# A change to a kernel

A Trainium2 kernel in raw Bass. Each change is traced through the code before it is run; then its result is given, and at the end why.

## The inputs

From the reference program:

~~~python
D_MODEL = 2048
BATCH = 1
SEQ = 256
DEPTH = 1
CHUNK = 64
HEAD_DIM = 64
N_HEADS_SWA = 16
N_KV_SWA = 4
N_HEADS_FOX = 16
WINDOW = 128
WINDOW_CHUNKS = WINDOW // CHUNK
Q_BLOCK = 128
ROPE_THETA = 10000.0
D_FF = 5632
CONV_W = 3
EPS = 1e-5
NEG_INF = -1e30
MIX_WIDTH = (N_HEADS_SWA + N_HEADS_FOX) * HEAD_DIM
SWA_Q = N_HEADS_SWA * HEAD_DIM
SWA_KV = N_KV_SWA * HEAD_DIM
FOX_W = N_HEADS_FOX * HEAD_DIM
IN_SPLITS = (SWA_Q, SWA_KV, SWA_KV, FOX_W, FOX_W, FOX_W, N_HEADS_FOX)
IN_WIDTH = SWA_Q + 2 * SWA_KV + 3 * FOX_W + N_HEADS_FOX
kernel_name = "hymba_swa_sink_fox_convffn"
_drawn_inputs = setup_inputs
def setup_inputs(seed: int = 0) -> dict:
    key = jax.random.key(seed)
    ks = jax.random.split(key, 14)
    f32 = jnp.float32
    x = jax.random.normal(ks[0], (BATCH, SEQ, D_MODEL), f32)
    norm_mix = 1.0 + 0.02 * jax.random.normal(ks[1], (DEPTH, D_MODEL), f32)
    w_in = jax.random.normal(ks[2], (DEPTH, D_MODEL, IN_WIDTH), f32) * D_MODEL ** -0.5
    sinks = 0.5 * jax.random.normal(ks[3], (DEPTH, N_HEADS_SWA), f32)
    b_f = jax.random.uniform(ks[4], (DEPTH, N_HEADS_FOX), f32, 1.0, 5.0)
    w_o = jax.random.normal(ks[5], (DEPTH, MIX_WIDTH, D_MODEL), f32) * MIX_WIDTH ** -0.5
    norm_ffn = 1.0 + 0.02 * jax.random.normal(ks[6], (DEPTH, D_MODEL), f32)
    w_up = jax.random.normal(ks[7], (DEPTH, D_MODEL, 2 * D_FF), f32) * D_MODEL ** -0.5
    conv_w = jax.random.normal(ks[8], (DEPTH, CONV_W, 2 * D_FF), f32) * CONV_W ** -0.5
    conv_b = 0.01 * jax.random.normal(ks[9], (DEPTH, 2 * D_FF), f32)
    w_down = jax.random.normal(ks[10], (DEPTH, D_FF, D_MODEL), f32) * D_FF ** -0.5
    norm_final = 1.0 + 0.02 * jax.random.normal(ks[11], (D_MODEL,), f32)
    return {"x": x, "norm_mix": norm_mix, "w_in": w_in, "sinks": sinks, "b_f": b_f,
            "w_o": w_o, "norm_ffn": norm_ffn, "w_up": w_up, "conv_w": conv_w,
            "conv_b": conv_b, "w_down": w_down, "norm_final": norm_final}
def setup_inputs(seed=0):
    import zlib
    import numpy as np
    out = dict(_drawn_inputs(seed))
    spreads = {}
    factors = {'norm_mix': 5.78, 'sinks': 8.0, 'norm_ffn': 3.85, 'conv_b': 8.0, 'norm_final': 2.909}
    for name, (base, spread) in spreads.items():
        noise = np.random.default_rng([zlib.crc32(name.encode()), seed]).standard_normal(out[name].shape)
        drawn = base * np.exp(spread * noise) if base else spread * noise
        out[name] = __import__('jax').numpy.asarray(drawn.astype(out[name].dtype))
    for name, factor in factors.items():
        out[name] = (out[name] * factor).astype(out[name].dtype)
    return out
~~~

## The kernel

This version passes the check below. Parts that the changes do not touch are left out, as marked.

~~~python
import numpy as np
import concourse.bass as bass
from concourse import mybir
from contextlib import ExitStack
F32 = mybir.dt.float32
R32 = mybir.dt.float32r
ALU = mybir.AluOpType
ACT = mybir.ActivationFunctionType
AX = mybir.AxisListType
P = 128
D = 2048
S = 256
KB = D // P
MT = S // P
HD = 64
NKV = 4
NH = 16
F = 5632
FB = F // P
EPS = 1e-5
QSCALE = HD ** -0.5
COL_QA, COL_KA, COL_VA = 0, 1024, 1280
COL_QF, COL_KF, COL_VF, COL_F = 1536, 2560, 3584, 4608
RING = 4
WARM = 9
WARM_AGAIN = 6
LEAD = 3
TILE = 1024
VA_COLS = 256 + NH
SLOT = 4 * VA_COLS
QUADS = 4
UP_PAIRS = FB // 4
QUAD_STEPS = 8
UP_DVE_STEPS = 10
GROUPS = D // 512
DOWN_TILES = FB // 2
T_QUAD = 8
QUAD_TILES = 16
VALUE_TILES = tuple(range(12, 16))
T_WO = T_QUAD + QUADS * QUAD_TILES
PAIRS = KB // 2
T_UP = T_WO + GROUPS * PAIRS
UP_TILES = 8
T_DOWN = T_UP + UP_PAIRS * 2 * UP_TILES
OUT_CUTS = (0, 512, 1024, 1536, D)
LAST = RING
SUM_KT = tuple(range(4, 14))
PLAIN_KT = tuple(kt for kt in range(DOWN_TILES) if kt not in SUM_KT)
SUMS_AFTER = ((9, 10, 11, 13, 14, 15, 17, 18, 19, 20), (4, 5, 7, 8, 9, 10, 12, 13, 14, 15))
EXTRA = 2
COMBINE = {0: (0,), 1: (1, 2), 2: (3,), 3: (4,)}
A11, A21, A12, A22 = (0, 0), (0, 1), (1, 0), (1, 1)
S2, S4, S3, S1 = range(4)
def down_plan():
    plan = []
    for g in range(2):
        for i, (half, kt) in enumerate((half, kt) for half in range(2) for kt in PLAIN_KT):
            plan.append((g, "plain", half, kt))
            if i in SUMS_AFTER[g]:
                plan += [(g, "sums", part, SUM_KT[SUMS_AFTER[g].index(i)]) for part in range(4)]
    return plan
DOWN = down_plan()
DOWN_END = len(DOWN)
T_END = T_DOWN + DOWN_END
GROUP_END = [max(t for t, d in enumerate(DOWN) if d[0] == g) + 1 for g in range(2)]
SUMS_END = [max(t for t, d in enumerate(DOWN) if d[0] == g and d[1] == "sums") + 1 for g in range(2)]
def sums_index(t):
    return sum(1 for d in DOWN[:t] if d[1] == "sums" and d[2] == 0)
def raw_slot(t):
    return t % RING if t < 4 * RING else (t - 3 * RING) % (RING + EXTRA)
def raw_before(t):
    return [s for s in range(t) if raw_slot(s) == raw_slot(t)]
def slot_loads(t):
    slot = raw_slot(t)
    return (T_DOWN // RING * 16 + (32 if slot % 2 == 0 else 0) if slot < RING else 0) + 16 * (len(raw_before(t)) + 1)
TSUMS = 2 * len(SUM_KT)
TSUM_TURNS = TSUMS // 2
TURN_DMAS = 10
assert TSUMS % 2 == 0
def turn_tile(turn, k):
    first, last = T_WO - 10, T_DOWN - 2
    return first + (turn * TURN_DMAS + k) * (last - first) // (TSUM_TURNS * TURN_DMAS)
WO_ORDER = [(0, 0), (0, 1), (0, 2), (0, 4), (0, 5), (0, 6), (1, 0), (1, 1), (1, 2), (1, 4),
            (0, 3), (0, 7), (1, 5), (1, 6), (1, 3), (1, 7)] + [(n, p) for n in (2, 3) for p in range(PAIRS)]
WO_LAST = [max(s for s, (g, _) in enumerate(WO_ORDER) if g == n) for n in range(GROUPS)]
WO_FIRST = [min(s for s, (g, _) in enumerate(WO_ORDER) if g == n) for n in range(GROUPS)]
BLOCK = 32
SIDE = P // BLOCK
TURN_TILES = (5, 5, 5, 4)
SQUARES_DONE = SIDE * SIDE
PARTS_A, PARTS_F = 16 * SIDE * SIDE, 2 * 16 * SIDE * SIDE
WO_TILES = len(WO_ORDER)
MOVES = {0: (0, 5), 1: (5, 9), 2: (9, 13), 3: (13, SIDE * SIDE)}
SUMS_AHEAD = 6
def step_of(j, v, per, c):
    return j * (2 * per) + (v * per + c)
def squares_of(n, s):
    after = s - WO_LAST[n]
    if not 0 <= after < TURN_TILES[n]:
        return ()
    return range(after * SQUARES_DONE // TURN_TILES[n], (after + 1) * SQUARES_DONE // TURN_TILES[n])
NEXT = QUAD_TILES
PE_SCORES = 13
SOFTMAX = 14
DVE_NORM_A = 15
ACT_EXP = {15: 0, NEXT: 1}
DVE_NORM = {NEXT: 0, NEXT + 1: 1}
TURN_A = NEXT
TURN = {NEXT + 1: 0, NEXT + 2: 1}
OUT_A = TURN_A + LEAD + RING
OUT = {s + LEAD + RING: p for s, p in TURN.items()}
PE_VALUES = NEXT + 6
EVACUATE = NEXT + 7
JOIN_VALUES = NEXT + 2
BIAS = 10
PARTED = (0, 2)
class Steps:
    def __init__(self, eng, sem):
        self.eng, self.sem, self.base, self.k, self.i, self.per = eng, sem, 0, 0, 0, 0
    def loop(self, i, first, per):
        self.base, self.k = self.base + self.k - first * per, 0
        self.i, self.per = i, per
    def end(self, passes_end):
        assert self.k == self.per, f"steps per pass: {self.k}"
        self.base, self.k, self.i, self.per = self.base + passes_end * self.per, 0, 0, 0
    def done(self, ins):
        ins.then_inc(self.sem, 1)
        self.k += 1
    def wait(self):
        self.eng.wait_ge(self.sem, self.i * self.per + (self.base + self.k))
class Sbuf:
    def __init__(self, nc):
        self.nc, self.cursor = nc, (nc.sbuf_base + 63) // 64 * 64
    def offset(self, remainder):
        self.cursor += (remainder - self.cursor) % 512
    def place(self, name, shape, dt=F32):
        t = self.nc.alloc_sbuf_tensor_at(name, shape, dt, offset=self.cursor)
        self.cursor += (4 * int(np.prod(shape[1:])) + 31) // 32 * 32
        return t
def program(nc, x, norm_mix, w_in, sinks, b_f, w_o, norm_ffn, w_up, conv_w, conv_b, w_down, norm_final,
            ident_c, tri_c, mask_b_c, cos_c, sin_c, out):
    ctx = ExitStack()
    with ctx:
        sbuf = Sbuf(nc)
        sb = sbuf.place
        def ps(name, shape):
            return ctx.enter_context(nc.psum_tensor(name, shape, F32))
        def sem(name):
            return ctx.enter_context(nc.semaphore(name))
# ... lines 150 to 177 left out
        prob = sb("prob", [P, 3072])
        prob_t = sb("prob_t", [P, 2560])
        cos_r = sb("cos_r", [P, S])
        sin_r = sb("sin_r", [P, S])
# ... lines 182 to 205 left out
        sbuf.cursor = region_end
        moved = sb("moved", [P, 4, MT, SIDE, BLOCK])
        ub = sb("ub", [P, 4, S + 2])
        conv_o = sb("conv_o", [P, 2, 4, S])
# ... lines 210 to 275 left out
        t13_dram = nc.dram_tensor("t13_dram", (TSUMS, P, TILE), F32).ap()
        t42_dram = nc.dram_tensor("t42_dram", (TSUMS, P, TILE), F32).ap()
        nft_dram = nc.dram_tensor("nft_dram", (NH, S), F32).ap()
        r2_dram = nc.dram_tensor("r2_dram", (MT, SIDE, BLOCK), F32).ap()
# ... lines 280 to 283 left out
        def narrow(t, slot):
            return t[:, slot, 0:TILE].rearrange("p (c n) -> p c n", c=4)
        def wide(t, slot):
            return t[:, slot, 0:TILE].rearrange("p (c n) -> p c n", c=2)
        def down_raw(t):
            return raw[:, raw_slot(t)] if raw_slot(t) < RING else (raw_4, raw_5)[raw_slot(t) - RING]
        def act_both(k):
            return act_split[:, k].rearrange("p a n -> p (a n)")
        def side_by_side(slot):
            return split[:, slot].rearrange("p a n -> p (a n)")[:, 0:2 * TILE].rearrange("p (c a n) -> p c a n", c=4, a=2)
        def with_gates(t, slot):
            return t[:, slot].rearrange("p (c n) -> p c n", c=4)
        flat = prob[:]
        rows = flat[:, D:D + 5 * P].rearrange("p (j n) -> p j n", j=5)
        prob_a = flat[:, 0:1024].rearrange("p (i n) -> p i n", i=8)
        prob_f = flat[:, 1024:2560].rearrange("p (a b n) -> p a b n", a=2, b=2)
        turned_a = flat[:, 0:1024].rearrange("p (a h g x) -> p a h g x", a=SIDE, h=2, g=2)
        turned_f = flat[:, 1024:2560].rearrange("p (r a h t i) -> p r a h t i", r=2, a=SIDE, h=2, t=3)
        quarters = ((0, 8), (1024, 6), (1792, 6))
        y_turned = [flat[:, i * 1024:(i + 1) * 1024].rearrange("p (k n) -> p k n", k=4) for i in range(2)]
        vq = flat[:, 2688:2880].rearrange("p (k n) -> p k n", k=3)
        sc_a = sc_ps[:].rearrange("p h (i n) -> p (h i) n", i=4)
        eps = small[:, 0:1]
        ss1 = small[:, 2:4]
        root1 = small[:, 4:6]
        r1c = small[:, 6:8]
        ss3 = small[:, 8:16].rearrange("p (m g) -> p m g", m=2)
        part3 = small[:, 16:18]
        root3 = small[:, 18:20]
        r3 = small[:, 20:22]
        ss2 = small[:, 28:36].rearrange("p (m g) -> p m g", m=2)
        tot2 = small[:, 36:38]
        root2 = small[:, 38:40]
        r2_block, r2_rows = conv_o[:, 1, 0, 0:BLOCK], conv_o[:, 0, 0, 0:BLOCK]
        r2c = r2_block[:, 0:MT]
        g1 = cst[:, 0:KB]
        g2 = cst[:, KB:2 * KB]
        def tap(j, b, n=1):
            return cst[:, bass.ds(32 + 88 * j + b, n)]
        block = ctx.enter_context(nc.Block())
        @block.sync
        def _(sp):
            def load_x(c):
                for m in range(MT):
                    sp.dma_start(nat[:, m, c * 512:(c + 1) * 512],
                                 x[0, m * P:(m + 1) * P, c * 512:(c + 1) * 512]).then_inc(d_x[c], 16)
            def load(t, slot, dst, src):
                sp.wait_ge(lo_done, t - (RING - 1))
                sp.dma_start(dst, src).then_inc(d_w[slot], 16)
            def blocks_out(part, q, landed):
                c0, n = quarters[part]
                sp.wait_ge(pt_s, q * 3 + (part + 1))
                for a in range(SIDE):
                    for b in range(SIDE):
                        sp.dma_start(flat[b * BLOCK:(b + 1) * BLOCK, c0 + a * n * BLOCK:c0 + (a + 1) * n * BLOCK],
                                     prob_t[a * BLOCK:(a + 1) * BLOCK, c0 + b * n * BLOCK:c0 + (b + 1) * n * BLOCK]).then_inc(landed, 16)
            def attention(s, q):
                if s == OUT_A:
                    blocks_out(0, q, d_pa)
                if s in OUT:
                    blocks_out(1 + OUT[s], q, d_pf)
            def load_unit(j, n, col, attend):
                for kt in range(4):
                    load(j * QUAD_TILES + (T_QUAD + 4 * n + kt), kt, narrow(raw, kt), win[kt][:, :, bass.ds(col, 256)])
                    if attend:
                        attention(4 * n + kt + NEXT, j - 1)
            for kt in range(4):
                va_slot, ka_slot = 2 * kt % RING, (2 * kt + 1) % RING
                if kt == 0:
                    load_x(0)
                    sp.dma_start(rows[0:KB, 0], norm_mix.rearrange("a (b p) -> (a b) p", p=P)).then_inc(d_nrm, 16)
                if 2 * kt >= RING:
                    sp.wait_ge(lo_done, 2 * kt - (RING - 1))
                sp.dma_start(with_gates(raw, va_slot)[:, :, 0:256], win[kt][:, :, COL_VA:COL_VA + 256]).then_inc(d_w[va_slot], 16)
                sp.dma_start(with_gates(raw, va_slot)[:, :, 256:VA_COLS], win[kt][:, :, COL_F:COL_F + NH]).then_inc(d_w[va_slot], 16)
                if 2 * kt >= RING:
                    sp.wait_ge(lo_done, 2 * kt + 1 - (RING - 1))
                sp.dma_start(narrow(raw, ka_slot), win[kt][:, :, COL_KA:COL_KA + 256]).then_inc(d_w[ka_slot], 16)
                if kt < 3:
                    load_x(kt + 1)
            for dst, src in ((cos_t[:], cos_c), (sin_t[:], sin_c), (tri_f[:], tri_c), (mask_b[:], mask_b_c)):
                sp.dma_start(dst, src).then_inc(d_tab, 16)
            def quad(j, attend):
                for n, col in enumerate((COL_QA, COL_KF, COL_QF, COL_VF)):
                    load_unit(j, n, j * 256 + col, attend)
                    if n == 2:
                        sp.wait_ge(nft_out, 16)
                        sp.wait_ge(fcum_s, 1)
                        sp.wait_ge(trig_s, 2)
                        sp.dma_start(key_bias[:, bass.ds(j * 4, 4), P:384],
                                     nft_dram[bass.ds(j * 4, 4)].partition_broadcast(P)).then_inc(d_bias, 16)
            quad(0, False)
            with sp.Fori(1, QUADS) as j:
                quad(j, True)
            for s, (n, pair) in enumerate(WO_ORDER):
                load(T_WO + s, s % RING, wide(raw, s % RING), wo[pair][:, :, n * 512:(n + 1) * 512])
                attention(s + NEXT, QUADS - 1)
            with sp.Fori(0, UP_PAIRS) as j:
                for v in range(2):
                    for kt in range(UP_TILES):
                        load(step_of(j, v, UP_TILES, T_UP + kt), kt % RING, wide(raw, kt % RING),
                             wup[kt][:, :, bass.ds(j * 512 + v * F, 512)])
            for t, (g, kind, part, kt) in enumerate(DOWN):
                if t < RING:
                    sp.wait_ge(lo_done, T_DOWN + t - (RING - 1))
                elif raw_before(t):
                    sp.wait_ge(lo_done, T_DOWN + raw_before(t)[-1] + 1)
                else:
                    sp.wait_ge(glo_s, UP_PAIRS)
                dst = down_raw(t)[:, 0:TILE]
                if kind == "plain" or part == 0:
                    sp.dma_start(dst.rearrange("p (c n) -> p c n", c=2),
                                 wdn[kt][:, :, (2 * g + part) * 512:(2 * g + part + 1) * 512]).then_inc(d_w[raw_slot(t)], 16)
                elif part == 1:
                    sp.dma_start(dst[:, 512:TILE], wdn[kt][:, 1, (2 * g + 1) * 512:(2 * g + 2) * 512]).then_inc(d_w[raw_slot(t)], 16)
                else:
                    j = sums_index(t - part)
                    sp.wait_ge(tsum_s, j + 1)
                    sp.dma_start(dst, (t13_dram, t42_dram)[part - 2][j]).then_inc(d_w[raw_slot(t)], 16)
            for m in range(MT):
                for k in (1, 0, 2, 3):
                    if k == 0 and m == 1:
                        continue
                    if k == 0:
                        sp.wait_ge(fin_a, 1)
                    else:
                        sp.wait_ge(fin_d, 3 * m + k)
                    cols = slice(OUT_CUTS[k], OUT_CUTS[k + 1])
                    sp.dma_start(out[0, m * P:(m + 1) * P, cols], nat[:, m, cols]).then_inc(d_out, 16)
            sp.wait_ge(d_out, 128)
        @block.gpsimd
        def _(pool):
            pool.memset(ones[:], 1.0).then_inc(ones_s, 1)
            pool.wait_ge(d_x[1], 32)
            for j in range(3):
                pool.dma_start(rows[0:2 * FB, 1 + j], conv_w[0, j].rearrange("(b p) -> b p", p=P)).then_inc(d_cnv, 16)
            pool.dma_start(rows[0:2 * FB, 4], conv_b.rearrange("a (b p) -> (a b) p", p=P)).then_inc(d_cnv, 16)
            for dst, src in ((nsink[:, 0], sinks[0].partition_broadcast(P)), (nsink[:, 1], sinks[0].partition_broadcast(P)), (bf_b[:], b_f[0].partition_broadcast(P))):
                pool.dma_start(dst, src).then_inc(d_cst, 16)
            for c in range(4):
                pool.wait_ge(d_x[c], 32)
            def weights(j):
                g = j // len(SUM_KT)
                return wdn[SUM_KT[j % len(SUM_KT)]], slice(g * TILE, (g + 1) * TILE), slice(g * TILE + 512, (g + 1) * TILE)
            def one_at_a_time(turn, step, i):
                if 5 * turn + step > 0:
                    pool.wait_ge(t_done[i], 16 * (5 * turn + step))
                pool.wait_ge(mm_done, turn_tile(turn, 2 * step + i))
            def sums_ready(turn):
                for i in range(2):
                    pool.wait_ge(t_done[i], 16 * 5 * (turn + 1))
                    if 2 * turn + i > 0:
                        pool.wait_ge(tsum_s, 2 * turn + i)
                    pool.memset(small[:, 94:95], 0.0).then_inc(tsum_s, 1)
# ... lines 438 to 463 left out
            def copy_group_a(j):
                pool.tensor_copy(kq[:], kta[:, bass.ds(j, 1), :].rearrange("p a n -> p (a n)"))
                pool.tensor_copy(vq, va[:, :, bass.ds(j * HD, HD)])
                pool.tensor_copy(nsq[:].rearrange("p h g e -> p g e h"),
                                 nsink[:, :, bass.ds(j * 4, 4)].rearrange("p g (e h) -> p g e h", h=2)).then_inc(quad_s, 1)
# ... lines 469 to 486 left out
        def _(act):
            act.dma_start(ident[:], ident_c).then_inc(d_id, 16)
            act.dma_start(rows[KB:2 * KB, 0], norm_ffn.rearrange("a (b p) -> (a b) p", p=P)).then_inc(d_nrm, 16)
            st = Steps(act, act_step)
            def split_hi(t, slot, paired=False):
                act.wait_ge(d_w[slot], (t - slot) * (16 // RING) + (48 if slot % 2 == 0 else 16))
                act.wait_ge(mm_done, t - (RING - 1))
                if paired:
                    ins = act.activation(side_by_side(slot)[:, :, 0], narrow(raw, slot), ACT.Copy)
                else:
                    ins = act.activation(hi[:, slot, 0:TILE], raw[:, slot, 0:TILE], ACT.Copy)
                ins.then_inc(hi_done, 1)
            def split_hi_early(t):
                slot, n = t % RING, SLOT if t % 2 == 0 else TILE
                act.wait_ge(d_w[slot], (t // RING + 1) * (32 if t % 2 == 0 else 16))
                if t >= RING:
                    act.wait_ge(mm_done, t - (RING - 1))
                act.activation(hi[:, slot, 0:n], raw[:, slot, 0:n], ACT.Copy).then_inc(hi_done, 1)
            def split_hi_part(t, c):
                act.wait_ge(d_w[t], 32)
                ins = act.activation(with_gates(hi, t)[:, c], with_gates(raw, t)[:, c], ACT.Copy)
                ins.then_inc(hi_done if c == 3 else hi_part, 1)
            def input_hi(c):
                act.wait_ge(x_t, c // 2 + 1)
                act.activation(act_hi[:, c], x_banks[c][:, 0:S], ACT.Copy, scale=g1[:, c:c + 1]).then_inc(xhi, 1)
            def square(m):
                for c in range(4):
                    act.wait_ge(d_x[c], 32)
                if m > 0:
                    st.wait()
                st.done(act.activation(flat[:, 0:D], nat[:, m, :], ACT.Square, accum_out=ss1[:, m:m + 1]))
            act.wait_ge(cst_t, 1)
            act.activation(cst[:, 0:2 * KB], pj[:, 3, 0:2 * KB], ACT.Copy).then_inc(cst_c, 1)
# ... lines 520 to 541 left out
            def rope_swap(scale):
                part = rope_a[:].rearrange("p a n -> p (a n)")
                for o in range(0, P, 32):
                    i = o ^ 32
                    ins = act.activation(swap[o:o + 32].rearrange("p a n -> p (a n)"), part[i:i + 32], ACT.Copy, scale=scale)
                ins.then_inc(swap_s, 1)
            def cross_half(pair, dst):
                act.activation(dst[:], pj[:, 2 * pair:2 * pair + 2, S:2 * S], ACT.Copy).then_inc(half_s, 1)
            def values():
                act.activation(vf[:, 0], pj[:, 2, S:2 * S], ACT.Copy, scale=r1c[:, 0:1])
                act.activation(vf[:, 1], pj[:, 3, S:2 * S], ACT.Copy, scale=r1c[:, 1:2]).then_inc(evac_a, 1)
# ... lines 553 to 571 left out
            def attention(s, q):
                if s == SOFTMAX:
                    act.wait_ge(maxa_s, q + 1)
                    for i in range(8):
                        act.activation(prob_a[:, i], sc_a[:, i], ACT.Exp, bias=stat_a[:, 0, i:i + 1],
                                       accum_out=stat_a[:, 1, i:i + 1])
                    act.activation(stat_a[:, 3], stat_a[:, 2], ACT.Exp).then_inc(expa_s, 1)
                if s in ACT_EXP:
                    p = ACT_EXP[s]
                    act.wait_ge(negmax_s, q * 2 + (p + 1))
                    for t, (c0, c1) in enumerate(((0, 128), (128, 384))):
                        for h in range(2):
                            pr = prob_f[:, p, h, c0:c1]
                            ins = act.activation(pr, pr, ACT.Exp, bias=stat_f[:, p, 0, 2 * t + h:2 * t + h + 1],
                                                 accum_out=stat_f[:, p, 1, 2 * t + h:2 * t + h + 1])
                    ins.then_inc(exp_s, 1)
                if s == EVACUATE:
                    for n, chunk in enumerate((0, 8)):
                        act.wait_ge(pv_s, q * 2 + (n + 1))
                        act.activation(mix_hi[:, bass.ds(q * 2 + chunk, 2), :].rearrange("p a n -> p (a n)"), tr_ps[:, n],
                                       ACT.Copy).then_inc(mixhi_s, 1)
# ... lines 593 to 641 left out
            def y_squares(n):
                if n > 0:
                    act.wait_ge(ysq_s, MT * n)
                for m in range(MT):
                    act.wait_ge(y_s, 2 * n + m + 1)
                    act.activation(ysq[:, m], nat[:, m, n * 512:(n + 1) * 512], ACT.Square,
                                   accum_out=ss2[:, m, n:n + 1]).then_inc(ysq_s, 1)
            def y_hi_turned(n):
                act.wait_ge(yturn_s, n + 1)
                for b in range(4):
                    k = 4 * n + b
                    act.activation(act_hi[:, k], y_turned[n % 2][:, b], ACT.Copy, scale=g2[:, k:k + 1]).then_inc(yhi_s, 1)
# ... lines 654 to 660 left out
            def root_of_squares(s):
                if s == 1:
                    act.wait_ge(y2_tot, 1)
                    act.activation(root2, tot2, ACT.Sqrt, bias=eps, scale=1.0 / D).then_inc(y2_root, 1)
                if s == 2:
                    act.wait_ge(r2_s, 3)
                    for a in range(SIDE):
                        act.dma_start(r2_dram[:, a], r2_rows[a * BLOCK:a * BLOCK + MT]).then_inc(r2_out, 16)
                if s == 5:
                    act.wait_ge(r2_out, 16 * SIDE)
                    act.dma_start(r2b[:], r2_dram.rearrange("m a i -> (m a i)").partition_broadcast(P)).then_inc(d_r2, 16)
            def move_blocks(j, v, first, last, tiles_done):
                act.wait_ge(mm_done, tiles_done)
                if not (isinstance(j, int) and 2 * j + v == 0):
                    act.wait_ge(u_s, step_of(j, v, 2, 0))
                for i in range(first, last):
                    a, b = divmod(i, SIDE)
                    rows = up_banks[v][a * BLOCK:(a + 1) * BLOCK].rearrange("p m (w b i) -> p m w b i", w=4, b=SIDE)[:, :, :, b]
                    ins = act.activation(moved[b * BLOCK:(b + 1) * BLOCK, :, :, a].rearrange("p w m i -> p m w i"), rows, ACT.Copy)
                return ins
            def conv_first(j, v, pair):
                act.wait_ge(u_s, step_of(j, v, 2, pair + 1))
                if pair == 0 and v == 1 and not (isinstance(j, int) and j == 0):
                    act.wait_ge(glo_s, j)
                for w in range(2 * pair, 2 * pair + 2):
                    act.activation(conv_o[:, v, w], ub[:, w, 2:S + 2], ACT.Identity, scale=tap(2, j * 4 + (w + v * FB)),
                                   bias=tap(3, j * 4 + (w + v * FB))).then_inc(c0_s, 1)
            def silu_gate(j):
                act.wait_ge(conv_s, j * 8 + 4)
                gate = conv_o[:, 0].rearrange("p w n -> p (w n)")
                act.activation(gate, gate, ACT.Silu).then_inc(silu_s, 1)
            def gated_hi(j):
                act.wait_ge(gated_s, j + 1)
                act.activation(g_hi[:, bass.ds(j * 4, 4), :].rearrange("p a n -> p (a n)"),
                               conv_o[:, 1].rearrange("p w n -> p (w n)"), ACT.Copy).then_inc(ghi_s, 1)
            def finish(j, v, s):
                if s in MOVES:
                    ins = move_blocks(j, v, *MOVES[s], step_of(j, v, UP_TILES, T_UP + UP_TILES))
                    if MOVES[s][1] == SIDE * SIDE:
                        ins.then_inc(moved_s, 1)
                if s in (5, 6):
                    conv_first(j, v, s - 5)
# ... lines 703 to 722 left out
            def squares(n):
                if n > 0:
                    act.wait_ge(zsq_s, n)
                for m in range(MT):
                    act.wait_ge(z_s, 2 * n + (m + 5))
                    ins = act.activation(z_gain[:, m], nat[:, m, n * 512:(n + 1) * 512], ACT.Square,
                                         accum_out=ss3[:, m, n:n + 1])
                ins.then_inc(zsq_s, 1)
            def down_hi(t):
                slot = t % RING
                g, kind, part, kt = DOWN[t]
                c0 = 512 if kind == "sums" and part == 1 else 0
                act.wait_ge(d_w[raw_slot(t)], slot_loads(t))
                act.wait_ge(mm_done, T_DOWN + t - (RING - 1))
                act.activation(hi[:, slot, c0:TILE], down_raw(t)[:, c0:TILE], ACT.Copy).then_inc(hi_done, 1)
            def sums_hi(q):
                act.wait_ge(s_fp, 4 * q + 4)
                act.activation(s_hi[:, q], sums[:, 0:384], ACT.Copy)
                act.activation(g_hi[:, 2 * SUM_KT[q], P:2 * P], sums[:, 384:512], ACT.Copy).then_inc(shi_s, 1)
            last_step = (UP_PAIRS - 1, 1)
            half = SIDE * SIDE // 2
            for t in range(DOWN_END):
                if t == 6:
# ... lines 746 to 785 left out
        def _(dve):
            st = Steps(dve, dve_step)
            def split_lo(t, slot, paired=False):
                dve.wait_ge(hi_done, t + 1)
                if paired:
                    both = side_by_side(slot)
                    dve.tensor_tensor(both[:, :, 1], narrow(raw, slot), both[:, :, 0].bitcast(F32),
                                      ALU.subtract).then_inc(lo_done, 1)
                    return
                n = SLOT if isinstance(t, int) and t < T_QUAD and t % 2 == 0 else TILE
                dve.tensor_tensor(lo[:, slot, 0:n], raw[:, slot, 0:n], hi[:, slot, 0:n].bitcast(F32),
                                  ALU.subtract).then_inc(lo_done, 1)
            def split_lo_part(t, c):
                if c == 3:
                    dve.wait_ge(hi_done, t + 1)
                else:
                    dve.wait_ge(hi_part, 3 * PARTED.index(t) + c + 1)
                ins = dve.tensor_tensor(with_gates(lo, t)[:, c], with_gates(raw, t)[:, c], with_gates(hi, t)[:, c].bitcast(F32),
                                        ALU.subtract)
                ins.then_inc(lo_done if c == 3 else lo_part, 1)
            def input_lo(c):
                dve.wait_ge(xhi, c + 1)
                dve.scalar_tensor_tensor(act_lo[:, c], x_banks[c][:, 0:S], g1[:, c:c + 1],
                                         act_hi[:, c].bitcast(F32), ALU.mult, ALU.subtract).then_inc(xlo, 1)
# ... lines 810 to 836 left out
            dve.wait_ge(d_id, 16)
            for m in range(MT):
                dve.tensor_scalar(diag[:, m], ident[:], r1c[:, m:m + 1], None, ALU.mult).then_inc(diag_done, 1)
            dve.wait_ge(d_tab, 64)
            dve.tensor_copy(tri[:], tri_f[:]).then_inc(tri_s, 1)
            def join_halves(pair, dst, n):
                dve.wait_ge(half_s, n)
                dve.tensor_tensor(dst[:], dst[:], pj[:, 2 * pair:2 * pair + 2, 0:S], ALU.add).then_inc(evac_d, 1)
                dve.wait_ge(evac_d, n)
            def rope(dst, scale):
                st.done(dve.scalar_tensor_tensor(rope_a[:], rope_a[:], scale,
                                                 cos_r[:].unsqueeze(1).broadcast_to([P, 2, S]), ALU.mult, ALU.mult))
                st.done(dve.tensor_tensor(swap[:], swap[:], sin_r[:].unsqueeze(1).broadcast_to([P, 2, S]), ALU.mult))
                st.wait()
                return dve.tensor_tensor(dst[:], rope_a[:], swap[:], ALU.add)
            split_lo(T_QUAD, 0)
            dve.wait_ge(evac_a, 1)
            for m in range(MT):
                st.done(dve.scalar_tensor_tensor(fg[:, 0, m], pj[:, m, 256:VA_COLS], r1c[:, m:m + 1],
                                                 bf_b[:], ALU.mult, ALU.add))
            st.wait()
            dve.scalar_tensor_tensor(fg[:, 1], fg[:, 0], -1.0, fg[:, 0], ALU.mult, ALU.max).then_inc(f_abs, 1)
            st.done(dve.tensor_scalar(fg[:, 4], fg[:, 0], 0.0, None, ALU.min))
            split_lo(T_QUAD + 1, 1)
            split_lo(T_QUAD + 2, 2)
            dve.wait_ge(f_ln, 1)
            st.wait()
            st.done(dve.tensor_tensor(fg[:, 5], fg[:, 3], fg[:, 4], ALU.subtract))
            st.wait()
            dve.tensor_copy(nlf_hi[:], fg[:, 5]).then_inc(nlf_s, 1)
            dve.wait_ge(nlf_s, 1)
            dve.tensor_tensor(nlf_lo[:], fg[:, 5], nlf_hi[:].bitcast(F32), ALU.subtract).then_inc(nlf_s, 1)
            join_halves(1, rope_a, 1)
            dve.wait_ge(r1b_done, 1)
            dve.tensor_tensor(cos_r[:], cos_t[:], r1b[:], ALU.mult).then_inc(trig_s, 1)
            dve.tensor_tensor(sin_r[:], sin_t[:], r1b[:], ALU.mult).then_inc(trig_s, 1)
            dve.wait_ge(trig_s, 2)
            def turn_quarters(part):
                c0, n = quarters[part]
                rows = flat[:, c0:c0 + n * P].rearrange("p (k b i) -> p b k i", k=n, b=SIDE)
                cols = prob_t[:, c0:c0 + n * P].rearrange("p (b k i) -> p b k i", k=n, b=SIDE)
                dve.transpose(cols, rows).then_inc(pt_s, 1)
            def attention(s, q):
                if s == SOFTMAX:
                    dve.wait_ge(quad_s, q + 1)
                    dve.wait_ge(sa_s, q + 1)
                    nsv = nsq[:].rearrange("p h g e -> p (h g e)")
                    st.done(dve.tensor_reduce(stat_a[:, 0], sc_a, AX.X, ALU.max, negate=True))
                    st.wait()
                    st.done(dve.tensor_tensor(stat_a[:, 0], stat_a[:, 0], nsv, ALU.min))
                    st.wait()
                    dve.tensor_tensor(stat_a[:, 2], stat_a[:, 0], nsv, ALU.subtract).then_inc(maxa_s, 1)
                for p in range(2) if s == SOFTMAX else ():
                    dve.wait_ge(fq_s, q + 1)
                    dve.wait_ge(bias_s, q + 1)
                    dve.wait_ge(sf_s, q * 2 + (p + 1))
                    bias = key_bias[:, bass.ds(q * 4, 4), :]
                    for t, (c0, c1) in enumerate(((0, 128), (128, 384))):
                        for h in range(2):
                            i = 2 * p + h
                            ins = dve.scalar_tensor_tensor(prob_f[:, p, h, c0:c1], fox_banks[p][h][:, c0:c1],
                                                           fq[:, t, i:i + 1], bias[:, i, c0:c1], ALU.add, ALU.add)
                    ins.then_inc(read_s, 1)
                    dve.wait_ge(read_s, q * 2 + (p + 1))
                    for t, (c0, c1) in enumerate(((0, 128), (128, 384))):
                        ins = dve.tensor_reduce(stat_f[:, p, 0, 2 * t:2 * t + 2], prob_f[:, p, :, c0:c1], AX.X, ALU.max,
                                                negate=True)
                    ins.then_inc(negmax_s, 1)
                if s == DVE_NORM_A:
                    dve.wait_ge(expa_s, q + 1)
                    st.done(dve.tensor_tensor(stat_a[:, 1], stat_a[:, 1], stat_a[:, 3], ALU.add))
                    st.wait()
                    st.done(dve.reciprocal(stat_a[:, 4], stat_a[:, 1]))
                    st.wait()
                    dve.tensor_tensor(prob_a, prob_a, stat_a[:, 4].unsqueeze(2).broadcast_to([P, 8, P]),
                                      ALU.mult).then_inc(proba_s, 1)
                if s == TURN_A:
                    dve.wait_ge(proba_s, q + 1)
                    turn_quarters(0)
                if s in DVE_NORM:
# ... lines 917 to 919 left out
                    st.wait()
                    for t, (c0, c1) in enumerate(((0, 128), (128, 384))):
                        pr = prob_f[:, p, :, c0:c1]
                        ins = dve.tensor_tensor(pr, pr, stat_f[:, p, 2, 2 * t:2 * t + 2].unsqueeze(2).broadcast_to([P, 2, c1 - c0]),
                                                ALU.mult)
                    ins.then_inc(prob_s, 1)
# ... lines 926 to 976 left out
            def make_y(n):
                for m in range(MT):
                    cols = nat[:, m, n * 512:(n + 1) * 512]
                    dve.tensor_tensor(cols, wo_banks[n % 2][m], cols, ALU.add).then_inc(y_s, 1)
            def turn_squares(n, squares):
                dve.wait_ge(y_s, 2 * n + 2)
                for i in squares:
                    a, b = divmod(i, SIDE)
                    rows = nat[a * BLOCK:(a + 1) * BLOCK, :, n * 512:(n + 1) * 512].rearrange(
                        "p m (k b i) -> p m k b i", k=4, b=SIDE)[:, :, :, b]
                    cols = y_turned[n % 2][b * BLOCK:(b + 1) * BLOCK].rearrange(
                        "p k (m a i) -> p m k a i", m=MT, a=SIDE)[:, :, :, a]
                    ins = dve.transpose(cols, rows)
                    if i == SQUARES_DONE - 1:
                        ins.then_inc(yturn_s, 1)
            def y_lo_turned(n):
                for b in range(4):
                    k = 4 * n + b
                    dve.wait_ge(yhi_s, k + 1)
                    dve.scalar_tensor_tensor(act_lo[:, k], y_turned[n % 2][:, b], g2[:, k:k + 1], act_hi[:, k].bitcast(F32),
                                             ALU.mult, ALU.subtract).then_inc(ylo_s, 1)
# ... lines 998 to 1008 left out
            def root_of_squares(s):
                if s == 0:
                    dve.memset(r2_block, 0.0).then_inc(r2_s, 1)
                    dve.wait_ge(ysq_s, MT * GROUPS)
                    dve.tensor_reduce(tot2, ss2, AX.X, ALU.add).then_inc(y2_tot, 1)
                if s == 2:
                    dve.wait_ge(y2_root, 1)
                    dve.wait_ge(r2_s, 1)
                    dve.reciprocal(r2c, root2).then_inc(r2_s, 1)
                    dve.wait_ge(r2_s, 2)
                    dve.transpose(r2_rows, r2_block).then_inc(r2_s, 1)
            def turn_moved(j, v):
                dve.wait_ge(moved_s, step_of(j, v, 1, 1))
                if not (isinstance(j, int) and 2 * j + v == 0):
                    dve.wait_ge(conv_s, step_of(j, v, 4, 0))
                st.done(dve.transpose(ub[:, :, 2:S + 2], moved[:].rearrange("p w m a i -> p w (m a i)")))
            def scale_rows():
                st.wait()
                for pair in range(2):
                    rows = ub[:, 2 * pair:2 * pair + 2, 2:S + 2]
                    dve.tensor_tensor(rows, rows, r2b[:].unsqueeze(1).broadcast_to([P, 2, S]), ALU.mult).then_inc(u_s, 1)
            def conv_rest(j, v, pair):
                for w in range(2 * pair, 2 * pair + 2):
                    dve.wait_ge(c0_s, step_of(j, v, 4, w + 1))
                    st.done(dve.scalar_tensor_tensor(conv_o[:, v, w], ub[:, w, 1:S + 1], tap(1, j * 4 + (w + v * FB)),
                                                     conv_o[:, v, w], ALU.mult, ALU.add))
                st.wait()
                for w in range(2 * pair, 2 * pair + 2):
                    dve.scalar_tensor_tensor(conv_o[:, v, w], ub[:, w, 0:S], tap(0, j * 4 + (w + v * FB)),
                                             conv_o[:, v, w], ALU.mult, ALU.add).then_inc(conv_s, 1)
            def gate(j):
                dve.wait_ge(silu_s, j + 1)
                dve.wait_ge(conv_s, j * 8 + 8)
                dve.tensor_tensor(conv_o[:, 1], conv_o[:, 0], conv_o[:, 1], ALU.mult).then_inc(gated_s, 1)
            def gated_lo(j):
                dve.wait_ge(ghi_s, j + 1)
                dve.tensor_tensor(g_lo[:, bass.ds(j * 4, 4), :].rearrange("p a n -> p (a n)"),
                                  conv_o[:, 1].rearrange("p w n -> p (w n)"),
                                  g_hi[:, bass.ds(j * 4, 4), :].rearrange("p a n -> p (a n)").bitcast(F32),
                                  ALU.subtract).then_inc(glo_s, 1)
            def first_tile(s):
                if s == 0:
                    st.done(dve.memset(ub[:, :, 0:2], 0.0))
                if squares_of(GROUPS - 1, WO_TILES + s):
                    turn_squares(GROUPS - 1, squares_of(GROUPS - 1, WO_TILES + s))
                if s + 1 == TURN_TILES[-1]:
                    y_lo_turned(GROUPS - 1)
# ... lines 1056 to 1084 left out
            def down_lo(t):
                slot = t % RING
                g, kind, part, kt = DOWN[t]
                c0 = 512 if kind == "sums" and part == 1 else 0
                dve.wait_ge(hi_done, T_DOWN + t + 1)
                dve.tensor_tensor(lo[:, slot, c0:TILE], down_raw(t)[:, c0:TILE], hi[:, slot, c0:TILE].bitcast(F32),
                                  ALU.subtract).then_inc(lo_done, 1)
            def add_values(q):
# ... lines 1093 to 1109 left out
            def sums_lo(q):
                dve.wait_ge(shi_s, q + 1)
                dve.tensor_tensor(s_lo[:, q], sums[:, 0:384], s_hi[:, q].bitcast(F32), ALU.subtract)
                dve.tensor_tensor(g_lo[:, 2 * SUM_KT[q], P:2 * P], sums[:, 384:512], g_hi[:, 2 * SUM_KT[q], P:2 * P].bitcast(F32),
                                  ALU.subtract).then_inc(slo_s, 1)
# ... lines 1115 to 1145 left out
            def make_z(n, m):
                cols = nat[:, m, n * 512:(n + 1) * 512]
                dve.tensor_tensor(cols, (p3, p8)[m], cols, ALU.add).then_inc(z_s, 1)
            def gain(n):
                dve.wait_ge(zsq_s, n + 1)
                for m in range(MT):
                    ins = dve.tensor_tensor(nat[:, m, n * 512:(n + 1) * 512], nat[:, m, n * 512:(n + 1) * 512],
                                            gfin[:, n * 512:(n + 1) * 512], ALU.mult)
                ins.then_inc(z_rms, 1)
            def move_blocks(first, last):
                for i in range(first, last):
                    a, b = divmod(i, SIDE)
                    rows = up_banks[1][a * BLOCK:(a + 1) * BLOCK].rearrange("p m (w b i) -> p m w b i", w=4, b=SIDE)[:, :, :, b]
                    dve.tensor_copy(moved[b * BLOCK:(b + 1) * BLOCK, :, :, a].rearrange("p w m i -> p m w i"), rows).then_inc(moved_d, 1)
            half = SIDE * SIDE // 2
            dve.wait_ge(mm_done, T_DOWN)
            for t in range(DOWN_END):
# ... lines 1163 to 1202 left out
            for m in range(MT):
# ... lines 1204 to 1210 left out
                st.wait()
                for c0, c1 in zip(OUT_CUTS[1:3], OUT_CUTS[2:4]):
                    dve.tensor_scalar(nat[:, m, c0:c1], nat[:, m, c0:c1], r3[:, m:m + 1], None, ALU.mult).then_inc(fin_d, 1)
                dve.wait_ge(zsq_s, 4 + m)
                dve.tensor_scalar(nat[:, m, 3 * 512:D], z_gain[:, m], r3[:, m:m + 1], None, ALU.mult).then_inc(fin_d, 1)
        @block.tensor
        def _(pe):
            pe.wait_ge(ones_s, 1)
            def warm(count):
                for n in range(count):
                    pe.matmul(pj[:, 2, 0:P], ones[:], ones[:], start=True, stop=True)
            warm(WARM)
            pe.wait_ge(d_id, 16)
            def turn_x_pair(pr):
                pe.wait_ge(d_x[pr // 2], 32)
                for c in (2 * pr, 2 * pr + 1):
                    if c >= 4:
                        pe.wait_ge(xlo, c - 3)
                    for m in range(MT):
                        ins = pe.transpose(x_banks[c][:, m * P:(m + 1) * P], nat[:, m, c * P:(c + 1) * P], ident[:])
                ins.then_inc(x_t, 1)
            for pr in range(2):
                turn_x_pair(pr)
                if pr == 0:
                    pe.wait_ge(d_nrm, 32)
                    pe.transpose(pj[:, 3, 0:2 * KB], rows[0:2 * KB, 0, :], ident[0:2 * KB, 0:2 * KB]).then_inc(cst_t, 1)
            warm(WARM_AGAIN)
            def mm3(dst, a_hi, a_lo, b_hi, b_lo, start=False):
                pe.matmul(dst, a_hi, b_hi, start=start, stop=False, skip_group_check=True)
                pe.matmul(dst, a_hi, b_lo, start=False, stop=False, skip_group_check=True)
                return pe.matmul(dst, a_lo, b_hi, start=False, stop=True, skip_group_check=True)
            def features(t, slot, pair, kt, first):
                pe.wait_ge(lo_done, t + 1)
                wh, wl = narrow(hi, slot), narrow(lo, slot)
                for c in range(4):
                    k = 4 * kt + c
                    for b in range(2):
                        bank = pj[:, 2 * pair + b]
                        pe.matmul(bank, wh[:, c, b * P:(b + 1) * P], act_both(k),
                                  start=first and c == 0, stop=False, skip_group_check=True)
                        ins = pe.matmul(bank[:, 0:S], wl[:, c, b * P:(b + 1) * P], act_hi[:, k], start=False, stop=True,
                                        skip_group_check=True)
                ins.then_inc(mm_done, 1)
            def tokens(t, slot, kt, first, scores_ready):
                pe.wait_ge(lo_done, t + 1)
                both = side_by_side(slot)
                for c in range(4):
                    for m in range(MT):
                        k, bank, rows = 4 * kt + c, pj[:, 2 + m], slice(m * P, (m + 1) * P)
                        if c == 3 and m == 1 and kt == PE_SCORES % 4:
                            scores_ready()
                        pe.matmul(bank, act_hi[:, k, rows], both[:, c].rearrange("p a n -> p (a n)"),
                                  start=first and c == 0, stop=False, skip_group_check=True)
                        ins = pe.matmul(bank[:, 0:S], act_lo[:, k, rows], both[:, c, 0], start=False, stop=True,
                                        skip_group_check=True)
                ins.then_inc(mm_done, 1)
# ... lines 1267 to 1295 left out
            def scores_ready(j, attend):
                pe.wait_ge(quad_s, j + 1)
                pe.wait_ge(krope_s, j + 2)
                pe.wait_ge(evac_d, j * 3 + 4)
                pe.wait_ge(kq_s, j * 2 + 2)
                if attend:
                    pe.wait_ge(expa_s, j)
                    pe.wait_ge(mixlo_s, j * 2)
                else:
                    pe.wait_ge(never_s, 1)
                    pe.wait_ge(cst_c, 2)
            def scores_a():
                for g, chunks, keys in ((0, (0, 3), (0, 128)), (1, (1, 2), (0, 64))):
                    for p in range(2):
                        for c in range(2):
                            for h in range(2):
                                half, c0 = slice(h * HD, (h + 1) * HD), g * 256 + p * P
                                n = 64 if chunks[c] == 0 else P
                                ins = pe.matmul(sc_ps[c * 64:c * 64 + 64, h, c0:c0 + n],
                                                qa[half, p, chunks[c] * 64:chunks[c] * 64 + 64],
                                                kq[half, keys[c]:keys[c] + n], start=g == 0 and p == 0, stop=True,
                                                skip_group_check=True)
                ins.then_inc(sa_s, 1)
            def scores_fox(p):
                for c0, q0, n in ((0, 0, 128), (128, 128, 256)):
                    for c in range(2):
                        for h in range(2):
                            half = slice(h * HD, (h + 1) * HD)
                            ins = pe.matmul(fox_banks[p][h][c * 64:c * 64 + 64, c0:c0 + n],
                                            qf[half, p, q0 + c * 64:q0 + c * 64 + 64], kf[half, p, 0:n], start=c0 == 0,
                                            stop=True, skip_group_check=True)
                ins.then_inc(sf_s, 1)
            def values_a(q):
                pe.wait_ge(d_pa, q * PARTS_A + PARTS_A)
                banks = [tr_ps[h * HD:(h + 1) * HD, 0].rearrange("k (e c a i) -> k a c e i", e=2, c=4, a=2) for h in range(2)]
                for a in range(2):
                    for h in range(2):
                        pe.matmul(banks[h][:, a, 0:2], vq[:, 0], turned_a[:, a, h].rearrange("p g x -> p (g x)"),
                                  start=a == 0, stop=True, skip_group_check=True)
                for v, c, g in ((1, 2, 1), (2, 3, 0)):
                    for h in range(2):
                        ins = pe.matmul(banks[h][:, :, c], vq[:, v], turned_a[:, 2:4, h, g],
                                        start=False, stop=True, skip_group_check=True)
                ins.then_inc(pv_s, 1)
            def values_fox(q):
                pe.wait_ge(vf_s, q + 1)
                pe.wait_ge(d_pf, q * PARTS_F + PARTS_F)
                for p in range(2):
                    for k in range(2):
                        for h in range(2):
                            i = p * 2 + h
                            dst = tr_ps[h * HD:(h + 1) * HD, 1, p * S:(p + 1) * S].rearrange("k (t a i) -> k a t i", t=2, a=SIDE)
                            ins = pe.matmul(dst[:, :, k:2], vf[:, k, i * HD:(i + 1) * HD], turned_f[:, p, :, h, 2 * k:2 + k],
                                            start=p == 0 and k == 0, stop=k == 1, skip_group_check=True)
                ins.then_inc(pv_s, 1)
            def attention(s, q):
                if s == PE_VALUES:
                    values_a(q)
                    values_fox(q)
# ... lines 1355 to 1449 left out
            def down_mm(bank, a_hi, a_lo, slot, c, start):
                cols = slice(c * 512, (c + 1) * 512)
                return mm3(bank, a_hi, a_lo, hi[:, slot, cols], lo[:, slot, cols], start=start)
            def down(t, tiles):
                g, kind, half, kt = DOWN[t]
                for c in range(2):
                    for m in tiles:
                        b, cols = 2 * kt + c, slice(m * P, (m + 1) * P)
                        bank = ((p2, p4), (p3, p8))[half][m]
                        first = kt == 0 and c == 0 and (half, m) != (1, 0)
                        ins = down_mm(bank, g_hi[:, b, cols], g_lo[:, b, cols], t % RING, c, first)
                return ins
# ... lines 1462 to 1464 left out
                def g_part(a):
                    b, m = a
                    return g_hi[:, 2 * kt + b, m * P:(m + 1) * P], g_lo[:, 2 * kt + b, m * P:(m + 1) * P]
                def s_part(i):
                    if i == S1:
                        return g_part(A21)
                    return s_hi[:, q, i * P:(i + 1) * P], s_lo[:, q, i * P:(i + 1) * P]
# ... lines 1472 to 1483 left out
            for t in range(DOWN_END - LAST):
# ... lines 1485 to 1489 left out
                if DOWN[t][1:3] == ("sums", 0) and kt == SUM_KT[0]:
                    if g == 0:
                        pe.wait_ge(moved_s, 2 * UP_PAIRS)
                        pe.wait_ge(moved_d, SIDE * SIDE // 2)
                    else:
                        pe.wait_ge(comb_s, 8)
# ... lines 1496 to 1517 left out
    def mask(valid):
        both = np.concatenate([valid(q, k[:, :P]), valid(q + P, k)], axis=1)
        return np.where(both, 0.0, -1e30).astype(np.float32)
# ... lines 1521 to 1527 left out
NAMES = ("x", "norm_mix", "w_in", "sinks", "b_f", "w_o", "norm_ffn", "w_up", "conv_w", "conv_b", "w_down", "norm_final")
def kernel(**inputs):
    import concourse.bacc as bacc
    from concourse.bass_utils import run_bass_kernel_spmd
    nc = bacc.Bacc("TRN2", target_bir_lowering=False, num_devices=1)
    arrays = {name: np.ascontiguousarray(inputs[name]) for name in NAMES}
    arrays.update(constants())
    args = [nc.dram_tensor(name, a.shape, mybir.dt.from_np(a.dtype), kind="ExternalInput").ap()
            for name, a in arrays.items()]
    result = nc.dram_tensor("result", (1, S, D), F32, kind="ExternalOutput").ap()
    program(nc, *args, result)
    return run_bass_kernel_spmd(nc, [arrays], core_ids=[0]).results[0]["result"]
~~~

## The check

Each version is built for the chip and then run in the instruction-level simulator with its race detector on. The run must end, and the outputs must be finite and agree with the reference within bounds. A version can fail by a data race, a semaphore race, a deadlock, NaN or inf, wrong values, a read of memory that it has not written, or a refusal by the build. The simulator fills memory that was never written with NaN and refuses most reads of bytes that still belong to an earlier tile.

## Change 1, to the kernel above

~~~diff
--- before.py
+++ after.py
@@ -88,7 +88,7 @@
 SIDE = P // BLOCK
 TURN_TILES = (5, 5, 5, 4)
 SQUARES_DONE = SIDE * SIDE
-PARTS_A, PARTS_F = 16 * SIDE * SIDE, 2 * 16 * SIDE * SIDE
+PARTS_A, PARTS_F = 16 * SIDE, 2 * 16 * SIDE
 WO_TILES = len(WO_ORDER)
 MOVES = {0: (0, 5), 1: (5, 9), 2: (9, 13), 3: (13, SIDE * SIDE)}
 SUMS_AHEAD = 6
@@ -334,9 +334,8 @@
                 c0, n = quarters[part]
                 sp.wait_ge(pt_s, q * 3 + (part + 1))
                 for a in range(SIDE):
-                    for b in range(SIDE):
-                        sp.dma_start(flat[b * BLOCK:(b + 1) * BLOCK, c0 + a * n * BLOCK:c0 + (a + 1) * n * BLOCK],
-                                     prob_t[a * BLOCK:(a + 1) * BLOCK, c0 + b * n * BLOCK:c0 + (b + 1) * n * BLOCK]).then_inc(landed, 16)
+                    sp.dma_start(flat[:, c0 + a * n * BLOCK:c0 + (a + 1) * n * BLOCK],
+                                 prob_t[a * BLOCK:(a + 1) * BLOCK, c0:c0 + n * P].rearrange("p (b x) -> p b x", b=SIDE)).then_inc(landed, 16)
             def attention(s, q):
                 if s == OUT_A:
                     blocks_out(0, q, d_pa)
@@ -873,7 +872,7 @@
             dve.wait_ge(trig_s, 2)
             def turn_quarters(part):
                 c0, n = quarters[part]
-                rows = flat[:, c0:c0 + n * P].rearrange("p (k b i) -> p b k i", k=n, b=SIDE)
+                rows = flat[:, c0:c0 + n * P].rearrange("p (k i b) -> p b k i", k=n, b=SIDE)
                 cols = prob_t[:, c0:c0 + n * P].rearrange("p (b k i) -> p b k i", k=n, b=SIDE)
                 dve.transpose(cols, rows).then_inc(pt_s, 1)
             def attention(s, q):
~~~

### Trace

1. The hunks in order.
 - `PARTS_A, PARTS_F` lose one factor `SIDE`: 256 and 512 become 64 and 128. They are the totals in waits on `d_pa` and `d_pf`.
 - `blocks_out` loses its `b` loop. One DMA per `a` writes all 128 partitions of `flat` from 32 partitions of `prob_t`, viewed as `p b x`.
 - `turn_quarters` reads `flat` as `(k i b)` instead of `(k b i)`. The `prob_t` layout and `pt_s` stay.

2. Do the counts agree? `blocks_out(0, q, d_pa)` runs once per quad with 4 DMAs of 16, so 64. `values_a` waits `q * PARTS_A + PARTS_A`: 64 for q=0, 128 for q=1, 256 for q=3. `OUT` has two entries, giving 8 DMAs on `d_pf`, so 128 per quad; `values_fox` waits 128 for q=0 and 512 for q=3. Each wait demands the full sum of what has been issued through that quad. The Trainium skill's DMA page warns that intermediate counts from overlapping DMAs prove nothing. Could a later quad's increments fill an earlier wait? Quad q+1's DMAs need `pt_s` at `(q+1) * 3 + part + 1`, which the next quad's transposes produce, the same gate as before. The ratio of posts to threshold is unchanged.

3. What does the new transpose put in `prob_t`? For n=8, column `k*128 + 4*i + b` is read in the order b, k, i: steps 1, 128, 4 with counts 4, 8, 32. `cols` is written in the order b, k, i with 32 contiguous elements per block. The VectorE transpose works in 32×32 blocks, so `prob_t[32a+i, c0 + b*256 + k*32 + r]` receives `prob[32a+r, k*128 + 4i + b]`. Sample: a=1, b=3, k=2, i=5, r=7 gives `prob_t[37, 839]` from `prob[39, 279]`; 279 is key 23 of block 2.

4. Where does the DMA put that? The source `[32, 4, n*32]` runs in the order i, b, x; the destination `[128, n*32]` runs in the order partition, x. Source (i, b) is therefore destination partition `4i + b`. The sample lands on partition 4*5+3 = 23, column 256 + 2*32 + 7 = 327. The old code sent key `32b' + i'` to partition `32b' + i'`; key 23 had b'=0, i'=23, landing on partition 23 at the same column. The two permutations cancel. First trip a=0, i=0, b=0: partition 0, key 0. Last, a=3, i=31, b=3: partition 127, key 127. For n=6 the columns are `c0 + a*192 + k*32 + r`, matching `turned_f`'s `(a h t i)` with 2*3*32 = 192 per a. The readers with `vq` and `vf` see the same layout.

5. Are the element counts and bounds right? Source 32*4*256 = 32768, destination 128*256 = 32768; for n=6, both are 24576. The furthest column is 1792 + 768 = 2560, the width of `prob_t` and within `flat`'s 3072. The ranks differ, 3 against 2, with equal totals and the same 1024- or 768-byte runs.

6. Does the DMA mis-address partitions? The Trainium skill's DMA page warns of SBUF patterns whose later dims step partitions. Here the source's later dims step 256 or 192 elements inside one row, and the destination steps partitions only in dim 0. Slowest dims 32 and 128 both divide by 16, so an engine takes 2 source partitions and 8 destination ones, which correspond.

7. Is the transpose operand legal? It has partition plus three free dims, fp32 in SBUF; the output is as before. The inner step of 4 elements is new for this operation. The Trainium skill does not state a unit-step requirement for it; it calls cacheline crossings a slowdown, not an error. This remains a small risk.

8. Can the wider writes race? The old pass also overwrote the whole quarter of `flat` after `sp.wait_ge(pt_s, q * 3 + (part + 1))`, which follows the transpose's entire read. The four destinations are disjoint in a: 0-255, 256-511, 512-767, 768-1023. Each source is a different partition group of `prob_t`. Readers wait for the full total, so finer ordering between the DMAs is unneeded. Parts of `attention` (DVE) and `quad` are left out; any use of the PARTS names there would scale with them.

9. Weighing: counts, bounds, ordering and the final layout all close. The riskiest new access is the DMA from 32 to 128 partitions paired with the step-4 transpose read; the line `"p (k i b) -> p b k i"` closes it, since key 4i+b lands on partition 4i+b. Refusal of the unequal DMA shapes or the strided transpose is the leftover risk. The forecast is a pass.

Verdict before the run: it passes the check (chance of passing: 87 in 100).

### Result

The version passed the check.

## Why change 1 passed

A near version was refused by the build:

~~~text
AssertionError: Cannot rearrange SBTensorHandle or PSumTensorHandle across different partitions
  line 367, in quad: load_unit(j, n, j * 256 + col, attend)
  line 348, in load_unit: attention(4 * n + kt + NEXT, j - 1)
  line 341, in attention: blocks_out(0, q, d_pa)
  line 337, in blocks_out: sp.dma_start(flat[:, c0 + a * n * BLOCK:c0 + (a + 1) * n * BLOCK].rearrange("(b p) x -> b p x", b=SIDE),
~~~

From that version to this one:

~~~diff
--- before.py
+++ after.py
@@ -335,6 +335,6 @@
                 sp.wait_ge(pt_s, q * 3 + (part + 1))
                 for a in range(SIDE):
-                    sp.dma_start(flat[:, c0 + a * n * BLOCK:c0 + (a + 1) * n * BLOCK].rearrange("(b p) x -> b p x", b=SIDE),
-                                 prob_t[a * BLOCK:(a + 1) * BLOCK, c0:c0 + n * P].rearrange("p (b x) -> b p x", b=SIDE)).then_inc(landed, 16)
+                    sp.dma_start(flat[:, c0 + a * n * BLOCK:c0 + (a + 1) * n * BLOCK],
+                                 prob_t[a * BLOCK:(a + 1) * BLOCK, c0:c0 + n * P].rearrange("p (b x) -> p b x", b=SIDE)).then_inc(landed, 16)
             def attention(s, q):
                 if s == OUT_A:
@@ -873,5 +873,5 @@
             def turn_quarters(part):
                 c0, n = quarters[part]
-                rows = flat[:, c0:c0 + n * P].rearrange("p (k b i) -> p b k i", k=n, b=SIDE)
+                rows = flat[:, c0:c0 + n * P].rearrange("p (k i b) -> p b k i", k=n, b=SIDE)
                 cols = prob_t[:, c0:c0 + n * P].rearrange("p (b k i) -> p b k i", k=n, b=SIDE)
                 dve.transpose(cols, rows).then_inc(pt_s, 1)
~~~

The easiest place to break was the partition order of the merged DMA. `flat[:, c0 + a * n * BLOCK:...]` keeps the 128 partitions in dim 0, and the source `"p (b x) -> p b x"` runs i, then b, then x, so source (i, b) reaches partition 4i + b. The transpose read `"p (k i b) -> p b k i"` puts key 4i + b at that source place. The two reorderings cancel and each key stays on its own partition. `PARTS_A` 64 and `PARTS_F` 128 match 4 and 8 DMAs of 16.

The near version wrote `flat[...].rearrange("(b p) x -> b p x", b=SIDE)`, splitting the partition dimension. The message states the rule that refused it: no rearranging of an SBUF tensor across partitions. The SBUF page agrees that partitions come from dim 0 alone. It also read `"p (k b i)"`; with a destination filled 4i + b that would misplace keys (not run).

The removed line of the near diff views the source as `"p (b x) -> b p x"`; the added line is the same as in change 1, `"p (b x) -> p b x"`, which keeps the partitions in dim 0. The strided transpose on a chip: not run.

The trace in hindsight. The forecast was right. Steps 3 and 4 decided it: `prob_t[37, 839]` from `prob[39, 279]`, then partition 23, column 327, recounts correctly. The counts of step 2 also hold (64, 128 and 256 on `d_pa`; 128 and 512 on `d_pf`). Step 2's closing on `pt_s` leaves out a line that holds back the next quad's scores: `pe.wait_ge(mixlo_s, j * 2)`. Step 8 leaves parts of `attention` and `quad` unseen. The pass settles, for the checker, step 7's doubt about the step-4 transpose read and step 9's about unequal DMA shapes; it settles nothing for the chip.

To carry over. When small block DMAs in SBUF are merged into one that spans partitions, check that dim 0 of each side still holds the partitions, then follow one sample element through the changed producer and the DMA to see that the two reorderings cancel.
